# A change to a kernel

A Trainium2 kernel in raw Bass. Each change is traced through the code before it is run; then its result is given, and at the end why.

## The inputs

From the reference program:

~~~python
D_MODEL = 1024
BATCH = 1
SEQ = 512
DEPTH = 2
N_META = 16
N_EVEN = (DEPTH + 1) // 2
N_ODD = DEPTH // 2
LRU_WIDTH = D_MODEL // 2
LRU_HEADS = 4
LRU_HEAD_DIM = LRU_WIDTH // LRU_HEADS
CONV_WIDTH = 4
LRU_C = 8.0
MLA_HEADS = 8
MLA_NOPE = 64
MLA_ROPE = 32
MLA_V = 64
MLA_Q_RANK = D_MODEL // 4
MLA_KV_RANK = D_MODEL // 8
ATTN_BLOCK = 128
EVEN_IN = 2 * LRU_WIDTH + MLA_Q_RANK + MLA_KV_RANK + MLA_ROPE
EVEN_MIX = LRU_WIDTH + MLA_HEADS * MLA_V
RET_HEADS = 4
RET_QK_DIM = D_MODEL // RET_HEADS
RET_V_DIM = 2 * RET_QK_DIM
RET_CHUNK = 128
RET_IN = 2 * RET_HEADS * RET_QK_DIM + 2 * RET_HEADS * RET_V_DIM
RET_MIX = RET_HEADS * RET_V_DIM
D_FF = 4 * D_MODEL
ROPE_BASE = 10000.0
DN_ALPHA = (2 * DEPTH) ** 0.25
DN_BETA = (8 * DEPTH) ** -0.25
EPS = 1e-5
NEG_INF = -1e30
N_MIXERS = 2
N_CONV_LAYERS = (DEPTH + N_MIXERS - 1) // N_MIXERS
N_ATTN_LAYERS = DEPTH // N_MIXERS
CONV_WIDTH_2 = 3
N_HEADS = 16
KV_LATENT = 128
N_IDX_HEADS = 8
IDX_DIM = 64
TOPK_MAX = 256
def setup_inputs(seed=0):
    out = dict(first_inputs(seed))
    for name, value in second_inputs(seed + 1).items():
        if name != "x":
            out[name + "_2"] = value
    return out
def setup_inputs(seed=0):
    import zlib
    import numpy as np
    out = dict(_drawn_inputs(seed))
    spreads = {}
    factors = {'ev_b_rg_a': 8.0,
     'ev_b_rg_x': 8.0,
     'ev_q_norm_g': 8.0,
     'ev_kv_norm_g': 8.0,
     'kv_norm_g_2': 8.0,
     'kidx_ln_g_2': 8.0,
     'kidx_ln_b_2': 8.0,
     'router_bg_2': 8.0,
     'router_be_2': 7.974}
    for name, (base, spread) in spreads.items():
        noise = np.random.default_rng([zlib.crc32(name.encode()), seed]).standard_normal(out[name].shape)
        drawn = base * np.exp(spread * noise) if base else spread * noise
        out[name] = __import__('jax').numpy.asarray(drawn.astype(out[name].dtype))
    for name, factor in factors.items():
        out[name] = (out[name] * factor).astype(out[name].dtype)
    return out
~~~

## The kernel

This version passes the check below. Parts that the changes do not touch are left out, as marked.

~~~python
import math
from contextlib import ExitStack, nullcontext
import numpy as np
import concourse.bass as bass
from concourse import mybir
F = mybir.dt.float32
FR = mybir.dt.float32r
U = mybir.dt.uint32
I = mybir.dt.int32
ALU = mybir.AluOpType
ACT = mybir.ActivationFunctionType
AX = mybir.AxisListType.X
T1 = 528
T2 = 512
# ... lines 15 to 30 left out
class Signal:
# ... lines 32 to 35 left out
    def mark(self, *keys, by=1):
        self.n += by
        for k in keys:
            self.at[k] = self.n
        return self.sem, by
# ... lines 41 to 45 left out
    def __getitem__(self, key):
        return self.sem, self.at.get(key, 0)
# ... lines 48 to 60 left out
class Engine:
# ... lines 62 to 66 left out
    def wait_ge(self, sem, n):
        if not self.real or self.seen.get(sem.name, 0) >= n:
            return
        assert n > 0, sem.name
        self.e.wait_ge(sem, n)
        self.seen[sem.name] = n
# ... lines 73 to 76 left out
    def act(self, o, i, fn, scale=1.0, bias=0.0, acc=None):
        if acc is None:
            return self.e.activation(o, i, fn, bias=bias, scale=scale)
        return self.e.activation(o, i, fn, bias=bias, scale=scale, accum_out=acc)
# ... lines 81 to 86 left out
    def ts(self, o, a, s1, s2, op0, op1=None):
        if op1 is None:
            return self.e.tensor_scalar(o, a, s1, None, op0)
        return self.e.tensor_scalar(o, a, s1, s2, op0, op1)
    def stt(self, o, a, s, b, op0, op1):
        return self.e.scalar_tensor_tensor(out=o, in0=a, scalar=s, in1=b, op0=op0, op1=op1)
# ... lines 93 to 104 left out
class Ring:
    def __init__(self, places, where, emptied):
        self.places = places
        self.holder = [None] * len(places)
        self.n = 0
        self.where = where
        self.emptied = emptied
    def take(self, e, key):
        i = self.n % len(self.places)
        self.n += 1
        if self.holder[i] is not None:
            self.emptied(e, self.holder[i])
        self.holder[i] = key
        self.where[key] = self.places[i]
        return self.places[i]
    def drain(self, e):
        for i, key in enumerate(self.holder):
            if key is not None:
                self.emptied(e, key)
            self.holder[i] = None
def program(nc, A, out):
    ctx = ExitStack()
    with ctx:
# ... lines 128 to 143 left out
        tmpA = sb("tmpA", [128, 6, T1])
# ... lines 145 to 149 left out
        ps = ctx.enter_context(nc.psum_tensor("ps", [128, 4096], F))
# ... lines 151 to 174 left out
        def split(u, T, p0=0, p1=128):
            if T == T1:
                return [(u[p0:p1, 512 * a:512 * a + 264], 264 * a, 264 * a + 264) for a in range(2)]
            return [(u[p0:p1, 0:T2], 0, T2)]
        def whole(u, T, p0=0, p1=128):
            if T == T1:
                return halves(u[p0:p1, :])[:, :, 0:264]
            return u[p0:p1, 0:T2]
# ... lines 183 to 193 left out
        Bd = nc.dram_tensor("bias_rows", (16, 640), F, kind="Internal").ap()
# ... lines 195 to 201 left out
        tb_in = [signal(f"tb{i}_in") for i in range(4)]
# ... lines 203 to 211 left out
        dve_init, dve_lru, dve_ln, dve_soft, dve_rot, dve_ret, dve_rows, dve_dsa, dve_route, dve_moe = (
            signal("dve_" + n) for n in
            ("init", "lru", "ln", "soft", "rot", "ret", "rows", "dsa", "route", "moe"))
        act_lru, act_ln, act_soft, act_ret, act_rows, act_dsa, act_moe = (
            signal("act_" + n) for n in ("lru", "ln", "soft", "ret", "rows", "dsa", "moe"))
        pool_lru, pool_ln, pool_rot, pool_rows, pool_moe = (
# ... lines 218 to 221 left out
        every += [const_in, vrow_in, x_in, rope_in, gate_in, grow_in, rot_in, decay_in, gb_in, bias_in, norm_in,
# ... lines 223 to 225 left out
                  act_dsa, act_moe, pool_lru, pool_ln, pool_rot, pool_rows, pool_moe]
        U_ = {}
        def emptied(e, key):
# ... lines 229 to 233 left out
        C8 = [(256 * i, 256) for i in range(8)]
        CX = [(512, 256), (768, 256), (1024, 256), (1280, 128), (0, 256), (256, 256)]
        CC = [(c + 256 * j, 256) for j in range(4) for c in (1024, 2048, 0)]
        LOADS = []
# ... lines 238 to 251 left out
        def need_mlp(l):
            for hf in range(2):
                need(A["mlp_w1"][l], 0, 8, [(2048 * hf + c, n) for c, n in C8])
# ... lines 255 to 277 left out
        need(W_AT, 0, 8, [(2432, 256)] + C8)
# ... lines 279 to 283 left out
        def load(e, n):
            srcs, _ = LOADS[n]
# ... lines 286 to 317 left out
        def split_lo(e):
            p = e.part
            if p == len(PARTS):
                return
            e.part += 1
            hi, lo = halves_of(p)
            e.wait_ge(*w_hi[p])
            e.tt(lo, part_view(p), hi.bitcast(F), ALU.subtract).then_inc(*w_lo.mark(p))
        def dense(e, stage, cols, K, rhs, T, units):
# ... lines 327 to 330 left out
            def by_upper(p, k, kg, u):
                xh, _, ev, _ = rhs(kg + k)
# ... lines 333 to 336 left out
            def by_lower(p, k, kn, kg, u, key):
                _, xl, _, ev = rhs(kg + k)
# ... lines 339 to 376 left out
        def dense_all(*a):
            for _ in dense(*a):
                pass
# ... lines 380 to 411 left out
        def start_act(e):
            e.wait_ge(*dve_init["vrow"])
            r = 0
            for name, n in VROWS:
                a = A[name]
                a = a if len(a.shape) == 2 else a[0]
                if name == "ev_conv_w" or name == "conv_k_2":
                    src = a.rearrange("w (r c) -> (w r) c", c=128)
                else:
                    src = a.rearrange("l (r c) -> (l r) c", c=128)
                e.dma(vrow[r:r + n, :], src).then_inc(*vrow_in.land("all"))
# ... lines 423 to 425 left out
            for f in range(8):
# ... lines 427 to 432 left out
                emptied(e, ("x", f))
                e.acp(HS[:, 0, f, :], hT[:, f, :]).then_inc(*x_hi.mark(("x", f)))
            e.wait_ge(*dve_emptied["vt"])
        def start_dve(e):
# ... lines 437 to 439 left out
            e.mset(tmpA[:, :, :], 0.0).then_inc(*dve_init.mark("tmp"))
            e.wait_ge(*const_in["all"])
            for f in range(8):
                if f == 5:
                    split_lo(e)
                    split_lo(e)
# ... lines 446 to 478 left out
        S, Q, SQ0, SQ1, MU, RS = (tmpA[:, i, :] for i in range(6))
# ... lines 480 to 499 left out
        def even_pe(e, units):
            units.drain(e)
            main, side = (Ring([PS[i] for i in x], U_, emptied) for x in ((0, 1), (2, 3)))
            for m in dense(e, "win", CX[:4], 8, even_x, T1, main):
# ... lines 504 to 512 left out
            for m in dense(e, "win", CX[4:], 8, even_x, T1, main):
# ... lines 514 to 528 left out
        def rms_act(e, what):
            srcs, n = RMS[what]
            for i, x in enumerate(srcs):
# ... lines 532 to 534 left out
                emptied(e, ("win", (8, 9, 10)[(what == "kv") * 2 + i]))
# ... lines 536 to 538 left out
            e.act(halves(MU), whole(U_["rms", what], T1), ACT.Sqrt, scale=1.0 / n, bias=eps5).then_inc(
                *act_emptied.mark(("rms", what)))
        def even_act(e):
            e.act(sm[:, 12:16], lam, ACT.Abs).then_inc(*act_lru.mark())
            e.wait_ge(*act_lru.now)
            e.act(sm[:, 12:16], sm[:, 12:16], ACT.Exp, scale=-1.0).then_inc(*act_lru.mark())
            e.wait_ge(*act_lru.now)
            e.act(sm[:, 12:16], sm[:, 12:16], ACT.Ln, bias=1.0).then_inc(*act_lru.mark("gam"))
            for m in range(4, 11):
# ... lines 548 to 562 left out
                if m == 10:
                    for c in range(4):
                        e.wait_ge(*dve_lru["d", c])
                        e.act(RG[:, c, :], RG[:, c, :], ACT.Sqrt, scale=-1.0).then_inc(*act_lru.mark(("mult", c)))
# ... lines 567 to 580 left out
        def even_dve(e):
            e.ts(sm[:, 16:20], lam, 0.0, 8.0, ALU.min, ALU.mult).then_inc(*dve_lru.mark())
            e.wait_ge(*act_lru["gam"])
            e.wait_ge(*dve_lru.now)
            e.stt(gam, sm[:, 12:16], -8.0, sm[:, 16:20], ALU.mult, ALU.add).then_inc(*dve_lru.mark("gam"))
            for m in range(4, 11):
                split_lo(e)
# ... lines 588 to 591 left out
                if m < 8:
                    c = m - 4
                    cw = [vec("ev_conv_w", 4 * j + c) for j in range(4)]
                    emptied(e, ("win", m))
                    e.wait_ge(*pool_lru["pad"])
                    e.ts(XC[:, c, :], pR[:, c, 0:T1], cw[0], vec("ev_conv_b", c), ALU.mult, ALU.add).then_inc(
                        *dve_lru.mark())
                    for j in range(1, 4):
                        e.wait_ge(*dve_lru.now)
                        e.stt(XC[:, c, :], pR[:, c, j:j + T1], cw[j], XC[:, c, :], ALU.mult, ALU.add).then_inc(
                            *dve_lru.mark(("conv", c)))
                if 5 <= m < 9:
                    c = m - 5
                    e.wait_ge(*act_emptied["r", c])
                    e.ts(RG[:, c, :], RG[:, c, :], gam[:, c:c + 1], None, ALU.mult).then_inc(*dve_lru.mark(("a", c)))
                if m == 9:
                    for c in range(4):
# ... lines 609 to 613 left out
                        e.stt(RG[:, c, :], XC[:, c, :], 1.0, RG[:, c, :], ALU.add, ALU.mult).then_inc(
# ... lines 615 to 619 left out
            for m in range(4):
                split_lo(e)
                if m == 0:
                    e.wait_ge(*act_emptied["rms", "q"])
                    e.recip(RS, MU).then_inc(*dve_lru.mark())
                    for i in range(2):
                        e.wait_ge(*dve_lru.now)
                        e.stt(pQ[:, i, :], pQ[:, i, :], vec("ev_q_norm_g", i), RS, ALU.mult, ALU.mult).then_inc(
                            *dve_lru.mark(("pQ", i)))
                if m == 1:
# ... lines 630 to 633 left out
                    e.stt(pKV, pKV, vec("ev_kv_norm_g", 0), RS, ALU.mult, ALU.mult).then_inc(*dve_lru.mark("pKV"))
# ... lines 635 to 674 left out
        OT = tmpA[:, 0:5, 0:512]
        rots = (tmpA[0:96, 5, :], P0[0:96, 0, :])
# ... lines 677 to 685 left out
        def mla_pe(e, units):
# ... lines 687 to 711 left out
            kb = Ring([PS[0], PS[1]], U_, emptied)
            tb = Ring([BANK[4], BANK[5]], U_, emptied)
            ob = Ring([BANK[6], BANK[7]], U_, emptied)
            for x in range(-3, 40):
                if x + 3 < 40:
                    h, i, t0, tn, n = qblock(x + 3)
                    u = kb.take(e, ("s", x + 3))
# ... lines 719 to 725 left out
                if 0 <= x + 1 < 40:
                    h, i, t0, tn, n = qblock(x + 1)
                    u = tb.take(e, ("pt", x + 1))
# ... lines 729 to 733 left out
                if x >= 0:
                    h, i, t0, tn, n = qblock(x)
                    if i == 0:
                        u_o = ob.take(e, ("o", h))
# ... lines 738 to 746 left out
                if x > 10 and x % 10 == 1:
                    turn_out_pe(e, kb, x // 10 - 1)
            turn_out_pe(e, kb, 3)
            kb.drain(e)
            tb.drain(e)
            ob.drain(e)
        def turn_out_pe(e, kb, f):
            u = kb.take(e, ("out", f))
# ... lines 755 to 758 left out
            kb.n += 1
        def mla_act(e):
# ... lines 761 to 765 left out
            for x in range(-3, 40):
                if 0 <= x + 2 < 40:
# ... lines 768 to 772 left out
                    e.act(P0[0:tn, (x + 2) % 3, 0:n], U_["s", x + 2][0:tn, 0:n], ACT.Exp, scale=SC96, bias=negm,
# ... lines 774 to 792 left out
        def mla_dve(e):
# ... lines 794 to 809 left out
            for x in range(-3, 40):
                if 0 <= x + 2 < 40:
# ... lines 812 to 819 left out
                    e.ts(negm, negm, -SC96, None, ALU.mult).then_inc(*dve_soft.mark(("max", x + 2)))
# ... lines 821 to 825 left out
                if x >= 0 and x % 5 == 4:
# ... lines 827 to 829 left out
                    for j in range(5):
# ... lines 831 to 833 left out
                        e.ts(OT[0:jn, j, 64 * h:64 * h + 64], u[0:jn, 64 * j:64 * j + 64], sm[0:jn, c:c + 1], None,
# ... lines 835 to 850 left out
        def sum_dve(e, stage, m, alpha):
            x = hT[:, m, :]
            e.wait_ge(*summed[stage, m])
            e.stt(fit(x, T1), fit(x, T1), alpha, whole(U_[stage, m], T1), ALU.mult, ALU.add).then_inc(
# ... lines 855 to 915 left out
        def ln_dve(e, l):
# ... lines 917 to 927 left out
            e.ts(sq, sq, 0.0, 1e-5, ALU.max, ALU.add).then_inc(*dve_ln.mark())
# ... lines 929 to 931 left out
            for i, (t0, tn) in enumerate(TT):
                e.ts(SQ0[:, t0:t0 + tn], ident[:, 128 - tn:128], rs[:, i:i + 1], None, ALU.mult).then_inc(
# ... lines 934 to 940 left out
            for m in range(8):
# ... lines 942 to 946 left out
                e.stt(halves(x), halves(x), vec(g + "_g", 8 * c + m), whole(U_["rs", l], T1), ALU.mult,
# ... lines 948 to 959 left out
        def mlp_pe(e, units, l):
            for hf in range(2):
                dense_all(e, ("w1", l), [(2048 * hf + 256 * i, 256) for i in range(8)], 8, ln_x(2 * l), T1, units)
                dense_all(e, ("w2", l, hf), C4, 16, half_x(l, hf), T1, units)
            ln_pe(e, units, 2 * l + 1)
        def mlp_act(e, l):
            for hf in range(2):
                for m in ups(hf):
# ... lines 968 to 972 left out
                    e.act(halves(x), whole(U_[("w1", l), m], T1), ACT.Relu).then_inc(*act_emptied.mark((("w1", l), m)))
# ... lines 974 to 980 left out
        def out_splits(e, split, m):
            for _ in range(1 if m % 2 else 3):
                split(e)
        def mlp_dve(e, l):
            for hf in range(2):
                for m in ups(hf):
                    i, x = m % 16, (MU, RS)[m % 2]
                    split_lo(e)
# ... lines 989 to 991 left out
                for m in range(8):
                    out_splits(e, split_lo, m)
# ... lines 994 to 1002 left out
        def out0_pe(e, units):
            dense_all(e, ("out", 0), C4, 8, mix0_x, T1, units)
# ... lines 1005 to 1010 left out
        def out0_dve(e):
            for m in range(8):
                split_lo(e)
# ... lines 1014 to 1024 left out
        vT = tmpA[:, 0:4, :]
        ta0, ta1 = tmpA[:, 4, :], tmpA[:, 5, :]
# ... lines 1027 to 1042 left out
        def ret_pe(e, units):
            for h in range(4):
                for n, m in enumerate(dense(e, "od", qk_cols(h), 8, ln_x(1), T1, units)):
                    if n == 2 and h > 0:
                        ret_norm_pe(e, units, h - 1)
                dense_all(e, "od", vg_cols(h), 8, ln_x(1), T1, units)
                for i, (t0, tn) in enumerate(TT):
                    u = units.take(e, ("vt", h, i))
                    for f in range(4):
                        emptied(e, ("od", 16 + 4 * h + f))
# ... lines 1053 to 1063 left out
                for f in range(4):
                    u = units.take(e, ("o", h, f))
                    for i in range(5):
                        emptied(e, ("vt", h, i))
# ... lines 1068 to 1076 left out
            dense_all(e, ("out", 1), C4, 16, mix1_x, T1, units)
# ... lines 1078 to 1087 left out
        def ret_scaled_act(e, h):
            e.wait_ge(*normed["ret", h])
            e.act(halves(ta0), whole(U_["rms", h], T1), ACT.Sqrt, scale=1.0 / 512, bias=eps5).then_inc(
# ... lines 1091 to 1146 left out
        def ret_dve(e):
            for h in range(4):
                for n, m in enumerate(tiles(qk_cols(h))):
                    split_lo(e)
# ... lines 1151 to 1162 left out
                for z in (0, 2):
                    x1, x2 = qk[:, z, :], qk[:, z + 1, :]
                    m = (2 * h if z == 0 else 8 + 2 * h)
                    emptied(e, ("od", m))
# ... lines 1167 to 1169 left out
                    emptied(e, ("od", m + 1))
# ... lines 1171 to 1176 left out
                for m in tiles(vg_cols(h)):
                    split_lo(e)
# ... lines 1179 to 1185 left out
                for j, (j0, jn) in enumerate(TT):
                    e.wait_ge(*scored["ret", h, j])
                    e.wait_ge(*decay_in[h])
                    e.stt(sT[0:jn, j, j0:T1], U_["s", h, j][0:jn, j0:T1], 1.0 / 16.0, Dt[0:jn, 0:T1 - j0], ALU.mult,
# ... lines 1190 to 1200 left out
            for m in range(8):
                out_splits(e, split_lo, m)
# ... lines 1203 to 1239 left out
        def backwards(a):
            (p, _), (_, n) = a.ap
# ... lines 1242 to 1244 left out
        def rows_x(l):
            if l == 0:
                return lambda k: (HS[:, 0, k, 16:T1], HS[:, 1, k, 16:T1], x_hi["ln", 3, k], x_lo_pool["ln", 3, k])
            return lambda k: (HS[:, 0, k, 16:T1], HS[:, 1, k, 16:T1], x_hi["rows", k], x_lo["rows", k])
        def proj_pe(e, units, l, K, rhs):
            def turn(m):
                u = units.take(e, ("turn", l, m))
                emptied(e, (("proj", l), m))
                for t in range(4):
                    q = e.tp(u[:, 128 * t:128 * t + 128], tmpA[:, m % 2, 128 * t:128 * t + 128], ident)
                q.then_inc(*turned.mark(("turn", l, m)))
            for m in dense(e, ("proj", l), C4, K, rhs, T2, units):
# ... lines 1257 to 1259 left out
        def proj_act(e, l, K):
            for m in range(8):
# ... lines 1262 to 1268 left out
                e.acp(tmpA[:, m % 2, 0:512], U_[("proj", l), m][:, 0:512]).then_inc(*act_emptied.mark((("proj", l), m)))
        def proj_dve(e, l, K):
            def add(m):
# ... lines 1272 to 1276 left out
                else:
                    e.wait_ge(*pool_rows["x", 1, 3])
                e.stt(x, x, ALPHA, U_["turn", l, m][:, 0:512].rearrange("p (a b) -> p a b", a=4), ALU.mult,
# ... lines 1280 to 1284 left out
            for m in range(8):
                if K == 16:
                    out_splits(e, split_lo, m)
                else:
                    split_lo(e)
# ... lines 1290 to 1304 left out
        def centre_dve(e, t, key):
# ... lines 1306 to 1309 left out
            if t % 2 == 0:
                e.ts(X[:, t, :], X[:, t, :], mv[:, 0:1], rs, ALU.subtract, ALU.mult).then_inc(
                    *dve_rows.mark(("centred", key, t)))
            else:
                e.stt(mv[:, 0:1], mv[:, 0:1], -1.0, rs, ALU.mult, ALU.mult).then_inc(*dve_rows.mark(("shift", key, t)))
        def centre_act(e, t, key):
            st, mv, rs = stats(t)
            if t % 2:
                e.wait_ge(*dve_rows["shift", key, t])
                e.act(X[:, t, :], X[:, t, :], ACT.Identity, scale=rs, bias=mv[:, 0:1]).then_inc(
# ... lines 1320 to 1336 left out
        def turn_act(e, key, parts):
            for f in range(1, 8, 2):
                g, b = factors(key, f)
                e.wait_ge(*turned["x", key, 3, f])
                e.act(xT(f), turn_bank(key, f), ACT.Identity, scale=g, bias=b).then_inc(
                    *act_emptied.mark(("bank", key, f // 2), ("xT", key, f)))
            if parts:
                for f in range(8):
                    emptied(e, ("xT", key, f))
                    e.acp(HS[:, 0, f, 16:T1], xT(f)).then_inc(*x_hi.mark(("rows", f)))
        def turn_dve(e, key, parts):
            for f in range(0, 8, 2):
                g, b = factors(key, f)
                e.wait_ge(*turned["x", key, 3, f])
                e.ts(xT(f), turn_bank(key, f), g, b, ALU.mult, ALU.add).then_inc(
# ... lines 1352 to 1357 left out
        def turn_pool(e, key):
# ... lines 1359 to 1361 left out
            for t in range(4):
# ... lines 1363 to 1365 left out
                e.tt(x, x, GB[:, 0, :], ALU.mult).then_inc(*pool_rows.mark())
                e.wait_ge(*pool_rows.now)
                e.tt(x, x, GB[:, 1, :], ALU.add).then_inc(*pool_rows.mark(("x",) + (KEYN[key],) + (t,)))
# ... lines 1369 to 1392 left out
        def bias_row():
            return tmpA[:, 0, 288:360]
        def finish_sp(e, l):
# ... lines 1396 to 1401 left out
            else:
                load_gb(e, (1, 0), pool_rows["x", 1, 3])
# ... lines 1404 to 1408 left out
        def conv_pe(e, units):
            dense_all(e, "conv", CC, 8, rows_x(0), T2, units)
# ... lines 1411 to 1417 left out
                        q = e.tp(u[:, 128 * f:128 * f + 128], hT[:, 4 * hf + f, 16 + 128 * t:144 + 128 * t], ident)
                    q.then_inc(*turned.mark(("rows", t, hf)))
            proj_pe(e, units, 0, 8, conv_y)
            finish_pe(e, units, 0)
        def conv_act(e):
            for m in CMS:
                i = m % 2
                split_hi(e)
                if 8 <= m < 16:
                    e.wait_ge(*summed["conv", m])
                    if m >= 10:
                        e.wait_ge(*dve_emptied["conv", m + 6])
                    e.acp(tmpA[:, i, 0:512], U_["conv", m][:, 0:512]).then_inc(*act_emptied.mark(("conv", m)))
                if m < 8:
                    e.wait_ge(*dve_emptied["conv", m])
                    e.acp(YS[:, 0, m, 0:512], tmpA[:, 2 + i, 0:512]).then_inc(*x_hi.mark(("conv", m)))
            e.wait_ge(*dve_emptied["vt2"])
            for t in range(4):
                e.wait_ge(*turned["rows", t, 1])
                e.acp(X[:, t, 512:1024], U_["rows", t, 1][:, 0:512]).then_inc(*act_emptied.mark(("rows", t, 1)))
            proj_act(e, 0, 8)
            finish_act(e, 0)
        def conv_dve(e):
            for m in CMS:
                i = m % 2
                split_lo(e)
                v = tmpA[:, 2 + i, 0:512]
                if m >= 16:
                    f = m - 16
                    e.wait_ge(*summed["conv", m])
                    e.wait_ge(*act_emptied["conv", m - 8])
                    e.wait_ge(*pool_rows["pad"])
                    e.tt(ub[:, i, 2:514], tmpA[:, i, 0:512], U_["conv", m][:, 0:512], ALU.mult).then_inc(
                        *dve_emptied.mark(("conv", m)))
                    e.wait_ge(*dve_emptied["conv", m])
                    if f >= 2:
                        e.wait_ge(*x_lo["conv", f - 2])
                    e.ts(v, ub[:, i, 0:512], vec("conv_k_2", f), None, ALU.mult).then_inc(*dve_rows.mark())
                    for j in (1, 2):
                        e.wait_ge(*dve_rows.now)
                        e.stt(v, ub[:, i, j:j + 512], vec("conv_k_2", 8 * j + f), v, ALU.mult, ALU.add).then_inc(
                            *dve_rows.mark(("conv", f)))
                if m < 8:
                    e.wait_ge(*summed["conv", m])
                    e.wait_ge(*dve_rows["conv", m])
                    e.tt(v, v, U_["conv", m][:, 0:512], ALU.mult).then_inc(*dve_emptied.mark(("conv", m)))
                    e.wait_ge(*x_hi["conv", m])
                    e.tt(YS[:, 1, m, 0:512], v, YS[:, 0, m, 0:512].bitcast(F), ALU.subtract).then_inc(
                        *x_lo.mark(("conv", m)))
            e.wait_ge(*turned["vt2"])
            e.cp(VT2, U_["vt2"][:, 0:64]).then_inc(*dve_emptied.mark("vt2"))
            e.ts(r64, iota[:, 0:64], -1.0, 64.0, ALU.mult, ALU.add).then_inc(*dve_rows.mark())
            e.ts(r8, iota[:, 0:8], -1.0, 8.0, ALU.mult, ALU.add).then_inc(*dve_rows.mark())
            for t in range(4):
                e.wait_ge(*turned["rows", t, 0])
                e.cp(X[:, t, 0:512], U_["rows", t, 0][:, 0:512]).then_inc(*dve_emptied.mark(("rows", t, 0)))
            proj_dve(e, 0, 8)
            finish_dve(e, 0)
        def conv_pool(e):
            e.wait_ge(*summed[("w2", 1, 1), 7])
            e.mset(ub[:, :, 0:2], 0.0).then_inc(*pool_rows.mark("pad"))
            finish_pool(e, 0)
        ar.at = base - 2048
        oB = ar.take(8, 512)
        oT = [hT[:, k, 0:512] for k in range(8)] + [oB[:, k, :] for k in range(8)]
        madd = ar.take(4, 512)
        ckvT = ar.take(512)
        ckv = ar.take(4, 128)
        kix = ar.take(4, 72)
        kT = ar.take(512)
        G3 = ar.take(256)
        qi = ar.take(4, 512)
        scs = [None] + [ar.take(128 * (i + 1)) for i in range(1, 4)]
# ... lines 1491 to 1501 stand in the diff
            us = [units.take(e, (key, i)) for i in range(2)]
            v = view_of(named[load_key], n, 8)
            e.wait_ge(*loaded(named[load_key]))
            for t in range(4):
                o = us[t // 2][:, 512 * (t % 2):512 * (t % 2) + n]
                for k in range(8):
                    if t == 0:
                        emptied(e, ("xT", key[1], k))
                    q = e.mm(o, xT(k)[:, 128 * t:128 * t + 128], v[:, k, :], k == 0, k == 7)
                q.then_inc(*summed.mark((key, t), *([load_key] if t == 3 else [])))
        def tok_out(key, t, n):
            return U_[key, t // 2][:, 512 * (t % 2):512 * (t % 2) + n]
        KV = ("kv", (0, 1))
        def dsa_pe(e, units):
            tok_pe(e, units, KV, 200, "kv")
            dense_all(e, "qi", [(2176, 256), (2432, 256)], 8, rows_x(1), T2, units)
            u = units.take(e, "kvt")
            for t in range(4):
                e.wait_ge(*dve_dsa["ckv", t])
                q = e.tp(u[:, 128 * t:128 * t + 128], ckv[:, t, :], ident)
            q.then_inc(*turned.mark("ckv"))
            for t in range(4):
                e.wait_ge(*dve_dsa["kix", t])
                q = e.tp(u[0:64, 512 + 128 * t:640 + 128 * t], kix[:, t, 0:64], ident)
            q.then_inc(*turned.mark("kix"))
# ... lines 1527 to 1549 stand in the diff
                    e.wait_ge(*act_emptied["q", h])
                    e.wait_ge(*act_dsa["ckvT"])
                    e.mm(u[:, 0:n], oT[h][:, 128 * r:128 * r + 128], ckvT[:, 0:n], True, True).then_inc(
                        *scored.mark(("dsa", x + 3)))
                if 0 <= x + 1 < 64:
                    r = (x + 1) % 4
                    u = tb.take(e, ("dp", x + 1))
                    e.wait_ge(*dve_dsa["p", x + 1])
                    for j in range(r + 1):
                        q = e.tp(u[:, 128 * j:128 * j + 128], P[:, (x + 1) % 3, 128 * j:128 * j + 128], ident)
                    q.then_inc(*turned.mark(("dp", x + 1)))
                if x >= 0:
                    h, r = x // 4, x % 4
                    if r == 0:
                        u_o = ob.take(e, ("do", h))
                    e.wait_ge(*act_emptied["dp", x])
                    for j in range(r + 1):
# ... lines 1567 to 1586 stand in the diff
                o = tok_out(KV, t, 200)
                ss, rs = sm[:, 160 + t:161 + t], sm[:, 168 + t:169 + t]
                e.wait_ge(*summed[KV, t])
                e.acp(ckv[:, t, :], o[:, 0:128]).then_inc(*act_dsa.mark(("ckv", t)))
                e.acp(kix[:, t, :], o[:, 128:200]).then_inc(*act_emptied.mark((KV, t // 2), ("kix", t)))
                e.wait_ge(*act_dsa["ckv", t])
                e.act(scs[1][:, 0:128], ckv[:, t, :], ACT.Square, acc=ss).then_inc(*act_dsa.mark(("ss", t)))
                e.wait_ge(*act_dsa["ss", t])
                e.act(rs, ss, ACT.Sqrt, scale=1.0 / 128, bias=eps6).then_inc(*act_dsa.mark(("rs", t)))
                e.wait_ge(*dve_dsa["var", t])
                e.act(sm[:, 184:185], sm[:, 183:184], ACT.Sqrt, bias=eps5).then_inc(*act_dsa.mark(("krs", t)))
            for m in range(17, 21):
                split_hi(e)
                if m % 2:
                    e.wait_ge(*summed["qi", m])
                    e.acp(qi[:, m - 17, :], U_["qi", m][:, 0:512]).then_inc(*act_emptied.mark(("qi", m)))
            e.wait_ge(*turned["ckv"])
            e.acp(ckvT, U_["kvt"][:, 0:512]).then_inc(*act_dsa.mark("ckvT"))
            e.wait_ge(*turned["kix"])
            e.acp(kT[0:64, :], U_["kvt"][0:64, 512:1024]).then_inc(*act_dsa.mark())
            e.acp(kT[64:128, :], U_["kvt"][0:64, 512:1024]).then_inc(*act_emptied.mark("kvt"))
# ... lines 1608 to 1626 stand in the diff
                    mx, den, inv = soft_cols(x + 2)
                    e.wait_ge(*dve_dsa["max", x + 2])
                    e.act(p, p, ACT.Exp, bias=mx, acc=den).then_inc(*act_dsa.mark(("exp", x + 2)))
                if 0 <= x + 1 < 64:
                    n = 128 * ((x + 1) % 4 + 1)
                    e.wait_ge(*turned["dp", x + 1])
                    if x + 1 >= 2:
                        e.wait_ge(*weighed["dsa", x - 1])
                    e.acp(PTd[:, (x + 1) % 2, 0:n], U_["dp", x + 1][:, 0:n]).then_inc(*act_emptied.mark(("dp", x + 1)))
                if x >= 0 and x % 4 == 3:
                    e.wait_ge(*weighed["dsa", x])
                    e.acp(oT[x // 4], U_["do", x // 4][:, 0:512]).then_inc(*act_emptied.mark(("do", x // 4)))
            e.wait_ge(*act_emptied["do", 15])
            for k in range(16):
                e.acp((HS, YS)[k // 8][:, 0, k % 8, 0:512], oT[k]).then_inc(*x_hi.mark(("dsa", k)))
            proj_act(e, 1, 16)
            finish_act(e, 1)
        def soft_cols(x):
            c = 192 + 4 * (x % 3)
            return sm[:, c:c + 1], sm[:, c + 1:c + 2], sm[:, c + 2:c + 3]
        def dsa_dve(e):
            for t in range(4):
                rs, k = sm[:, 168 + t:169 + t], kix[:, t, 0:64]
                st, mv = sm[:, 176:182], sm[:, 182:184]
                e.wait_ge(*act_dsa["rs", t])
                e.recip(rs, rs).then_inc(*dve_dsa.mark())
                e.wait_ge(*dve_dsa.now)
                e.wait_ge(*norm_in["g"])
                e.stt(ckv[:, t, :], ckv[:, t, :], rs, G3[:, 0:128], ALU.mult, ALU.mult).then_inc(
                    *dve_dsa.mark(("ckv", t)))
                e.wait_ge(*act_emptied["kix", t])
                if t > 0:
                    e.wait_ge(*act_dsa["krs", t - 1])
                e.e.bn_stats(st, k).then_inc(*dve_dsa.mark())
                e.wait_ge(*dve_dsa.now)
                e.e.bn_aggr(mv, st).then_inc(*dve_dsa.mark(("var", t)))
                e.wait_ge(*act_dsa["krs", t])
                e.recip(sm[:, 185:186], sm[:, 184:185]).then_inc(*dve_dsa.mark())
                e.wait_ge(*dve_dsa.now)
                e.ts(k, k, mv[:, 0:1], sm[:, 185:186], ALU.subtract, ALU.mult).then_inc(*dve_dsa.mark())
                e.wait_ge(*dve_dsa.now)
                e.tt(k, k, G3[:, 128:192], ALU.mult).then_inc(*dve_dsa.mark())
                e.wait_ge(*dve_dsa.now)
                e.tt(k, k, G3[:, 192:256], ALU.add).then_inc(*dve_dsa.mark(("kix", t)))
                w = kix[:, t, 64:72]
                e.ts(w, w, 8.0 ** -0.5, None, ALU.mult).then_inc(*dve_dsa.mark(("w", t)))
            for m in range(17, 21):
                split_lo(e)
                if m % 2 == 0:
# ... lines 1676 to 1700 stand in the diff
                    e.wait_ge(*dve_dsa.now)
                    e.e.match_replace(wk[:, 0:n], m8, src[:, 0:n], SENT).then_inc(*dve_dsa.mark())
                    e.wait_ge(*dve_dsa.now)
                    src = wk
# ... lines 1705 to 1720 stand in the diff
                    p = P[:, (x + 2) % 3, 0:n]
                    mx, den, inv = soft_cols(x + 2)
                    e.wait_ge(*scored["dsa", x + 2])
                    e.wait_ge(*tb_in[h % 4][h])
                    if x + 2 >= 3:
                        e.wait_ge(*turned["dp", x - 1])
                    e.stt(p, U_["ds", x + 2][:, 0:n], SC128, backwards(TB[:, h % 4, 0:n]), ALU.mult, ALU.add).then_inc(
                        *dve_emptied.mark(("ds", x + 2)))
                    e.wait_ge(*dve_emptied["ds", x + 2])
                    e.e.tensor_tensor_reduce(p, p, madd[:, r, 0:n], 1.0, SENT, ALU.add, ALU.max, mx).then_inc(
                        *dve_dsa.mark())
                    e.wait_ge(*dve_dsa.now)
                    e.ts(mx, mx, -1.0, None, ALU.mult).then_inc(*dve_dsa.mark(("max", x + 2)))
                if 0 <= x + 1 < 64:
                    p = P[:, (x + 1) % 3, 0:128 * ((x + 1) % 4 + 1)]
                    mx, den, inv = soft_cols(x + 1)
                    e.wait_ge(*act_dsa["exp", x + 1])
                    e.recip(inv, den).then_inc(*dve_dsa.mark())
                    e.wait_ge(*dve_dsa.now)
                    e.ts(p, p, inv, None, ALU.mult).then_inc(*dve_dsa.mark(("p", x + 1)))
            for k in range(16):
                e.wait_ge(*x_hi["dsa", k])
                H_ = (HS, YS)[k // 8]
                e.tt(H_[:, 1, k % 8, 0:512], oT[k], H_[:, 0, k % 8, 0:512].bitcast(F), ALU.subtract).then_inc(
                    *x_lo.mark(("dsa", k)))
            proj_dve(e, 1, 16)
            finish_dve(e, 1)
        def dsa_pool(e):
            for h in range(16):
                i = h % 4
                src = bass.AP(Bd.tensor, 640 * h, [[1, 128], [1, 512]])
                e.wait_ge(*lut_out["all"])
                e.wait_ge(*dve_rows["y1", (0, 1), 3])
                if h >= 4:
                    e.wait_ge(*dve_emptied["ds", 4 * (h - 4) + 3])
                e.dma(TB[:, i, :], src).then_inc(*tb_in[i].land(h))
            finish_pool(e, 1)
        def dsa_sp(e):
            e.wait_ge(*dve_rows["y1", (0, 1), 3])
            e.dma(G3[:, 0:128], spread(A["kv_norm_g_2"], 0, 128)).then_inc(*norm_in.land())
            e.dma(G3[:, 128:192], spread(A["kidx_ln_g_2"], 0, 64)).then_inc(*norm_in.land())
            e.dma(G3[:, 192:256], spread(A["kidx_ln_b_2"], 0, 64)).then_inc(*norm_in.land("g"))
        ar.at = base
        xg = ar.take(NG, 512)
        xgT = ar.take(2, 4, 128)
        hs = ar.take(2, 256)
        hhT = ar.take(2, 2, CAP)
        yy = ar.take(3, 512)
        ovw = ar.take(3, 2048)
        ar.at = base
        yl = ar.take(6, 1024)
        YL = [(yl[:, 2 * t, :], yl[:, 2 * t + 1, :]) for t in range(3)] + [(HX[:, 0:1024], HX[:, 1024:2048])]
        flat = tmpA[:, :, :].rearrange("p a b -> p (a b)")
        at = [0]
        def tk(n):
            v = flat[:, at[0]:at[0] + n]
            at[0] += n
            assert at[0] <= 6 * T1
            return v
        lg = tk(4 * 72).rearrange("p (a b) -> p a b", a=4)
        bb = tk(72)
        em, big, E_ = tk(256), tk(512), tk(512)
        Es = tk(256).rearrange("p (a b) -> p a b", a=4)
        cum = tk(320).rearrange("p (a b) -> p a b", a=5)
        ext, inc, ovb, jk = tk(64), tk(64), tk(64), tk(64)
        Pk, Bk = big[:, 0:256].rearrange("p (a b) -> p a b", a=2), em[:, 0:2 * NB].rearrange("p (a b) -> p a b", a=2)
        g8, oh, x8 = tk(32), tk(32), tk(32)
        m1, m2, gv, ev_, gs, t4, x4 = (tk(4) for _ in range(7))
        eif, pos, ovk, qv = (tk(8) for _ in range(4))
        bl = tk(8)
        idv, idw, idx_ = tk(NB), tk(NB), tk(NB)
        oe = tk(16)
        ig = smu[:, 32:32 + NB]
# ... lines 1794 to 1825 left out
        def moe_load(e, l, n):
# ... lines 1827 to 1835 left out
            if c == 2:
                src, dst = W.rearrange("(p o) n -> p o n", o=2), v.rearrange("p (o n) -> p o n", o=2)
            else:
                src, dst = W.rearrange("(h p o) n -> p h (o n)", h=2, o=4), v.rearrange("p (h n) -> p h n", h=2)
            e.dma(dst, src).then_inc(*wsignal(l, n).land(("moe", l, n)))
# ... lines 1841 to 1846 left out
        def route_pe(e, units, l):
# ... lines 1848 to 1855 left out
            u = units.take(e, ("idx", l))
            for c in range(8):
                e.wait_ge(*dve_route["onehot", l, c])
                e.mm(u[:, 0:NB], Pk[:, c % 2, :], Bk[:, c % 2, :], c == 0, c == 7).then_inc(*ranked.mark(("idx", l, c)))
        def turn_rows(e, units, key, src):
            v = src.rearrange("s (p o) -> s o p", o=4)
# ... lines 1862 to 1875 left out
        def turn_h(e, units, key, src):
            v = src[CAP:2 * CAP, :].rearrange("s (p o) -> s o p", o=2)
# ... lines 1878 to 1922 left out
        def moe_act(e, l):
# ... lines 1924 to 1927 left out
            for x in range(-1, 65):
# ... lines 1929 to 1940 left out
                if x == 2:
                    for t in range(4):
                        e.wait_ge(*rows_out[l])
                        e.wait_ge(*pool_rows["x", 2 * l, 3])
                        e.act(X[:, t, :], X[:, t, :], ACT.Identity, scale=ALPHA).then_inc(*act_moe.mark(("alpha", l)))
# ... lines 1946 to 1952 left out
        def route_dve(e, l):
# ... lines 1954 to 1982 left out
            e.ts(g8, oh, -SENT, SENT, ALU.mult, ALU.add).then_inc(*step.mark())
# ... lines 1984 to 1989 left out
            for k, mk in enumerate((m1, m2)):
# ... lines 1991 to 2000 left out
                e.ts(eif[:, 4 * k:4 * k + 4], ev_, -1.0, 64.0, ALU.mult, ALU.add).then_inc(*step.mark())
                e.wait_ge(*step.now)
                if k == 0:
                    e.stt(em, ek_, SENT, em, ALU.mult, ALU.add).then_inc(*step.mark())
# ... lines 2005 to 2013 left out
            e.ts(ext, cnt, float(CAP), None, ALU.is_gt).then_inc(*step.mark())
            for i in range(2, 512 // CAP):
                e.wait_ge(*step.now)
                e.stt(ext, cnt, float(CAP * i), ext, ALU.is_gt, ALU.add).then_inc(*step.mark())
# ... lines 2018 to 2031 left out
            e.ts(qv, pos, float(CAP), None, ALU.is_ge).then_inc(*step.mark())
            for i in range(2, 512 // CAP):
                e.wait_ge(*step.now)
                e.stt(qv, pos, float(CAP * i), qv, ALU.is_ge, ALU.add).then_inc(*step.mark())
            e.wait_ge(*step.now)
            e.stt(pos, qv, -float(CAP), pos, ALU.mult, ALU.add).then_inc(*step.mark())
            e.wait_ge(*step.now)
            e.stt(bl, ovk, 63.0, qv, ALU.add, ALU.add).then_inc(*step.mark())
# ... lines 2040 to 2042 left out
            e.ts(qv, qv, 1.0, None, ALU.min).then_inc(*step.mark())
# ... lines 2044 to 2048 left out
            for c in range(8):
                if c >= 2:
                    e.wait_ge(*ranked["idx", l, c - 2])
                e.ts(Pk[:, c % 2, :], slot_of, pos[:, c:c + 1], None, ALU.is_equal).then_inc(*step.mark())
                e.ts(Bk[:, c % 2, :], iota[:, 0:NB], bl[:, c:c + 1], aid[:, c:c + 1], ALU.is_equal, ALU.mult).then_inc(
                    *step.mark(("onehot", l, c)))
            e.wait_ge(*ranked["idx", l, 7])
            e.cp(idv, U_["idx", l][:, 0:NB]).then_inc(*dve_emptied.mark(("idx", l)))
            e.wait_ge(*dve_emptied["idx", l])
            e.ts(idw, idv, 0.0, BIG + 1.0, ALU.is_equal, ALU.mult).then_inc(*step.mark())
            e.wait_ge(*step.now)
            e.stt(idv, idv, -1.0, idw, ALU.add, ALU.add).then_inc(*step.mark())
            e.wait_ge(*step.now)
            e.ts(idx_, idv, 512.0, -512.0, ALU.is_ge, ALU.mult).then_inc(*step.mark())
# ... lines 2063 to 2065 left out
            e.ts(idx_, idx_, 2.0, half, ALU.mult, ALU.add).then_inc(*step.mark())
            e.wait_ge(*step.now)
            e.cp(ig, idx_).then_inc(*step.mark(("ig", l)))
            e.ts(idw, idv, 2.0, half, ALU.mult, ALU.add).then_inc(*step.mark())
# ... lines 2070 to 2072 left out
            e.ts(t4, x4, 1.0, None, ALU.add).then_inc(*step.mark())
# ... lines 2074 to 2079 left out
        def over_step(e, l, j):
            step = dve_moe
            if j < NOV:
                e.ts(jk, ovb, float(j), None, ALU.is_le).then_inc(*step.mark())
                e.wait_ge(*step.now)
                e.stt(jk, inc, float(j), jk, ALU.is_gt, ALU.mult).then_inc(*step.mark())
# ... lines 2086 to 2123 left out
        def scatter(e, src, b):
            return e.e.indirect_dma_start(Yh, bass.IndirectOffsetOnAxis(ap=isc[:, b:b + 1], axis=0), src, None,
                                          bounds_check=2047, oob_is_err=False)
        def moe_pool(e, l):
            for t in range(4):
                e.wait_ge(*pool_rows["x", 2 * l, t])
# ... lines 2130 to 2167 left out
        def over_sp(e, l, j):
# ... lines 2169 to 2171 left out
            for c in range(3):
                W = EW[l][c][bass.ds(x, 1), :, :] if e.real else EW[l][c][0:1, :, :]
# ... lines 2174 to 2179 left out
        def over_pe(e, l, j):
            units = Ring(PS, U_, emptied)
# ... lines 2182 to 2228 left out
        def combine_dve(e, l, last):
# ... lines 2230 to 2242 left out
            for t in range(4):
                e.wait_ge(*y_in[t][l])
                e.stt(X[:, t, :], YL[t][0], wt[:, t:t + 1], X[:, t, :], ALU.mult, ALU.add).then_inc(*dve_rows.mark())
                e.wait_ge(*dve_rows.now)
                e.stt(X[:, t, :], YL[t][1], wt[:, 4 + t:5 + t], X[:, t, :], ALU.mult, ALU.add).then_inc(
# ... lines 2248 to 2255 left out
        def combine_sp(e, l):
# ... lines 2257 to 2264 left out
            load_gb(e, (l, 1), pool_rows["x", 2 * l, 3])
        PS = [ps[:, 1024 * i:1024 * i + 1024] for i in range(4)]
        BANK = [ps[:, 512 * i:512 * i + 512] for i in range(8)]
        def tensor(e):
            units = Ring(PS, U_, emptied)
# ... lines 2270 to 2311 left out
        def pool(e):
# ... lines 2313 to 2325 left out
            for t in range(3):
                e.wait_ge(*dve_rows["g", t])
                e.tt(X[:, t, :], X[:, t, :], GB[:, 1, :], ALU.add).then_inc(*pool_rows.mark(("out", t)))
        def sync(e):
# ... lines 2330 to 2347 left out
            for t in range(4):
                e.wait_ge(*(pool_rows if t < 3 else dve_rows)["out", t])
# ... lines 2350 to 2357 left out
        def _(e):
            tensor(Engine(e, True))
        @block.scalar
        def _(e):
            scalar(Engine(e, True))
        @block.vector
        def _(e):
            vector(Engine(e, True))
        @block.gpsimd
        def _(e):
            pool(Engine(e, True))
        @block.sync
        def _(e):
# ... lines 2371 to 2432 left out
~~~

## The check

Each version is built for the chip and then run in the instruction-level simulator with its race detector on. The run must end, and the outputs must be finite and agree with the reference within bounds. A version can fail by a data race, a semaphore race, a deadlock, NaN or inf, wrong values, a read of memory that it has not written, or a refusal by the build. The simulator fills memory that was never written with NaN and refuses most reads of bytes that still belong to an earlier tile.

## Change 1, to the kernel above

~~~diff
--- before.py
+++ after.py
@@ -1491,11 +1491,11 @@
         wk = tmpA[:, 2, 0:512]
         m8 = ar.take(8)
         TB = ar.take(4, 512)
-        rl = (tmpA[:, 0, 0:512], tmpA[:, 1, 0:512])
+        rl = [tmpA[:, i, 0:512] for i in (0, 1, 3, 4, 5)]
         P, PTd = tmpA[:, 0:3, 0:512], tmpA[:, 3:5, 0:512]
         SC128 = 128.0 ** -0.5
-        AHEAD = 7
-        QROUNDS = {1 + AHEAD * hp: hp for hp in range(8) if 1 + AHEAD * hp <= 48}
+        QROUNDS = (9, 10, 13, 20, 23, 27, 33, 36, 39, 42, 45)
+        BEFORE = {1: 0, 2: 4, 3: 8}
         def kv_tok(k):
             return xT(k)
         def tok_pe(e, units, key, n, load_key):
@@ -1527,23 +1527,23 @@
             e.wait_ge(*act_emptied["kvt"])
             for i in range(4):
                 emptied(e, ("qi", 17 + i))
+            heads = dense(e, "q", C8, 8, rows_x(1), T2, units)
+            done = 0
             for i in range(1, 4):
+                while done < BEFORE[i]:
+                    done = next(heads) + 1
                 n = 128 * (i + 1)
                 for h in range(8):
                     p = 64 * (h % 2)
                     u = units.take(e, ("idx", i, h))
                     e.mm(u[:, 0:n], qi[p:p + 64, h // 2, 128 * i:128 * i + 128], kT[p:p + 64, 0:n], True,
                          True).then_inc(*scored.mark(("idx", i, h)))
-            for hp in range(HPS):
-                dense_all(e, "q", [(256 * hp, 256)], 8, rows_x(1), T2, units)
+            for _ in heads:
+                pass
             units.drain(e)
-            kb, tb, ob, qb = (Ring([BANK[i], BANK[i + 1]], U_, emptied) for i in (0, 2, 4, 6))
-            hp = HPS
+            kb, tb, ob = (Ring([BANK[i], BANK[i + 1]], U_, emptied) for i in (0, 2, 4))
             for x in range(-3, 64):
                 if x + 3 < 64:
-                    if hp < 8 and (x + 3) % 8 == 4:
-                        dense_all(e, "q", [(256 * hp, 256)], 8, rows_x(1), T2, qb)
-                        hp += 1
                     h, r = (x + 3) // 4, (x + 3) % 4
                     n = 128 * (r + 1)
                     u = kb.take(e, ("ds", x + 3))
@@ -1567,20 +1567,20 @@
                         q = e.mm(u_o[:, 128 * r:128 * r + 128], ckv[:, j, :], PTd[:, x % 2, 128 * j:128 * j + 128], j == 0,
                                  j == r)
                     q.then_inc(*weighed.mark(("dsa", x)))
-            for r_ in (kb, tb, ob, qb):
+            for r_ in (kb, tb, ob):
                 r_.drain(e)
             proj_pe(e, units, 1, 16, dsa_y)
             finish_pe(e, units, 1)
-        HPS = len(QROUNDS)
         def dsa_y(k):
             H_ = (HS, YS)[k // 8]
             return H_[:, 0, k % 8, 0:512], H_[:, 1, k % 8, 0:512], x_hi["dsa", k], x_lo["dsa", k]
-        def project_act(e, hp):
-            for m in (2 * hp, 2 * hp + 1):
+        def project_act(e, ms):
+            for m in ms:
                 split_hi(e)
                 e.wait_ge(*summed["q", m])
                 if m == 0:
                     e.wait_ge(*summed["kv"])
+                    e.wait_ge(*pool_rows["x", 1, 3])
                 e.acp(oT[m], U_["q", m][:, 0:512]).then_inc(*act_emptied.mark(("q", m)))
         def dsa_act(e):
             for t in range(4):
@@ -1608,19 +1608,14 @@
             for i in range(1, 4):
                 n = 128 * (i + 1)
                 for h in range(8):
+                    y = 8 * i + h
                     e.wait_ge(*scored["idx", i, h])
-                    if (i, h) >= (1, 2):
-                        e.wait_ge(*dve_dsa["rl", (8 * i + h - 2) // 8, (h - 2) % 8])
-                    e.act(rl[h % 2][:, 0:n], U_["idx", i, h][:, 0:n], ACT.Relu, scale=0.125).then_inc(
+                    if y >= 13:
+                        e.wait_ge(*dve_dsa["rl", (y - 5) // 8, (y - 5) % 8])
+                    e.act(rl[y % 5][:, 0:n], U_["idx", i, h][:, 0:n], ACT.Relu, scale=0.125).then_inc(
                         *act_emptied.mark(("idx", i, h)))
-            e.wait_ge(*pool_rows["x", 1, 3])
-            for hp in range(HPS):
-                project_act(e, hp)
-            hp = HPS
+                project_act(e, range(BEFORE[i], BEFORE.get(i + 1, 16)))
             for x in range(-3, 64):
-                if x + 3 < 64 and hp < 8 and (x + 3) % 8 == 4:
-                    project_act(e, hp)
-                    hp += 1
                 if 0 <= x + 2 < 64:
                     r = (x + 2) % 4
                     p = P[:, (x + 2) % 3, 0:128 * (r + 1)]
@@ -1676,25 +1671,24 @@
                     e.wait_ge(*summed["qi", m])
                     e.cp(qi[:, m - 17, :], U_["qi", m][:, 0:512]).then_inc(*dve_emptied.mark(("qi", m)))
             e.cp(madd[:, 0, 0:128], tri).then_inc(*dve_dsa.mark(("madd", 0)))
+            rounds = 0
             for i in range(1, 4):
                 n = 128 * (i + 1)
                 sc = scs[i]
                 for h in range(8):
-                    wc = kix[:, i, 64 + h:65 + h]
+                    wc, y = kix[:, i, 64 + h:65 + h], 8 * i + h
                     e.wait_ge(*act_emptied["idx", i, h])
                     if h == 0:
                         e.wait_ge(*dve_dsa["w", i])
-                        e.ts(sc[:, 0:n], rl[0][:, 0:n], wc, None, ALU.mult).then_inc(*dve_dsa.mark(("rl", i, h)))
+                        e.ts(sc[:, 0:n], rl[y % 5][:, 0:n], wc, None, ALU.mult).then_inc(*dve_dsa.mark(("rl", i, h)))
                     else:
                         e.wait_ge(*dve_dsa["rl", i, h - 1])
-                        e.stt(sc[:, 0:n], rl[h % 2][:, 0:n], wc, sc[:, 0:n], ALU.mult, ALU.add).then_inc(
+                        e.stt(sc[:, 0:n], rl[y % 5][:, 0:n], wc, sc[:, 0:n], ALU.mult, ALU.add).then_inc(
                             *dve_dsa.mark(("rl", i, h)))
                 e.wait_ge(*dve_dsa["rl", i, 7])
                 e.tt(sc[:, n - 128:n], sc[:, n - 128:n], tri, ALU.add).then_inc(*dve_dsa.mark(("sc", i)))
-            rounds = 0
-            for i in range(1, 4):
-                n = 128 * (i + 1)
-                src = scs[i]
+                split_lo(e)
+                src = sc
                 e.wait_ge(*dve_dsa["sc", i])
                 for r in range(16):
                     e.e.max(m8, src[:, 0:n]).then_inc(*dve_dsa.mark())
@@ -1705,16 +1699,12 @@
                     rounds += 1
                     if rounds in QROUNDS:
                         split_lo(e)
-                        split_lo(e)
                 e.ts(madd[:, i, 0:n], wk[:, 0:n], SENT, NEG, ALU.not_equal, ALU.mult).then_inc(
                     *dve_dsa.mark(("madd", i)))
             e.wait_ge(*dve_dsa["madd", 3])
-            hp = HPS
             for x in range(-3, 64):
-                if x + 3 < 64 and hp < 8 and (x + 3) % 8 == 4:
+                if x in (0, 1):
                     split_lo(e)
-                    split_lo(e)
-                    hp += 1
                 if 0 <= x + 2 < 64:
                     h, r = (x + 2) // 4, (x + 2) % 4
                     n = 128 * (r + 1)
~~~

### Trace

1. Hunks in order:
 - `rl` becomes five rows of `tmpA` (0, 1, 3, 4, 5). `QROUNDS` becomes eleven round numbers. `BEFORE` is new.
 - `dsa_pe` makes one generator `heads` over `C8`, advanced before each index group, then finished. The ring `qb` on banks 6 and 7 goes.
 - `project_act` takes a list of tiles and gains the wait on `pool_rows["x", 1, 3]` at m = 0.
 - `dsa_act` uses slot `y % 5`, and projects after each group.
 - `dsa_dve` merges scoring and rounds per i, and moves its splits.

2. Are the split counts kept? Old DVE: `QROUNDS` held 1, 8, 15, 22, 29, 36, 43, so 14 splits, plus 2 in the attention loop: 16. New DVE: 3 (one per i), 11 (each value is at most the 48 rounds run), and 2 at x = 0, 1: 16. New ACT: range(0,4), range(4,8), range(8,16), one `split_hi` each: 16. `C8` has eight chunks of two tiles: 16 parts. The part counters therefore reach `proj` in the old state.

3. Do DVE splits come in time for the PE? `for _ in heads: pass` needs all 16 low parts before `("ds", 0)` is scored, while DVE waits for `scored["dsa", 0]` at x = -2 and makes its last two splits at x = 0 and 1. By then DVE has made 14 splits. With no lead, the PE would wait for parts 14 and 15 for ever. Is there a lead? `start_dve` makes two splits at f == 5. `even_dve` then makes 7 + 4 = 11, and `CX` holds 2+2+2+1+2+2 = 11 tiles. So the two from the start are a lead of 2. `if p == len(PARTS): return` is also the guard a lead would need at the end. MLA lines are left out, so persistence of the lead there is inferred. With lead 2, the 14 splits cover q parts 2 to 15, and the two at x = 0, 1 belong to `proj`.

4. Middle points with that lead. After scoring i = 1, DVE splits part 2, then 3, 4, 5 at rounds 9, 10, 13. ACT's `split_hi` at m = 0 makes high part 2 before it waits for `summed["q", 0]`, whose parts 0 and 1 are already split. High part 3 comes at m = 1, after q0; 4 after q1; 5 after q2. q3 needs low part 3, made at round 9, which waits only for high 3. No cycle appears. For i = 2: part 6, then 20, 23, 27 give 7, 8, 9; the PE needs up to 7 before idx(3,·). For i = 3: part 10, then 33, 36, 39, 42, 45 give 11 to 15. ACT makes high 10 to 17 at m = 8 to 15, each before a sum that needs at most part m. DVE's low 16 and 17 find their high parts ready.

5. Does `done = next(heads) + 1` count tiles? "qi" starts at column 2176 and is named 17, so m is column/128 and q yields 0 to 15. Three trips of the group loop: i = 1 draws none; i = 2 draws until m = 3; i = 3 until m = 7; the rest are 8 to 15. ACT asks for sums 0–3, 4–7, 8–15 after the same groups. This needs the yield to follow the tile's increment. The body of `dense` is left out. A yield after a wait for the next tile's low part would still be covered by the two-part lead.

6. PSUM units. The ring gives idx(1,0..7), q0..q3, idx(2,0..7), q4..q7, idx(3,0..7), q8..q15. ACT empties precisely in that order: relu of group i, then the q copies. From idx(1,4) on, each `take` waits for the holder four before, already earlier in ACT's order. Then `units.drain(e)` precedes `kb`, `tb`, `ob` on banks 0–5; nothing remains in 6 and 7. No shared bank is left unordered.

7. Slots of `rl`. y runs 8 to 31. y = 8..12 use indices 3, 4, 0, 1, 2, all distinct. y = 13 takes index 3 and waits for `dve_dsa["rl", 1, 0]`, the reader of y = 8. y = 18: (13//8, 13%8) = (1, 5), the reader of y = 13. y = 31 waits for (3, 2), y = 26. Readers use `rl[y % 5]` with the same y after `act_emptied["idx", i, h]`. At i = 2, y = 16..20 wait for y = 11..15, all of group 1, except y ≥ 21 which wait within group 2. No cyclic wait: DVE finishes group 1 without ACT's group 2.

8. Does the first write to rows 3, 4, 5 race with older users? Conv's `v` and the routing views in `flat` are DVE work mostly. DVE's `dve_emptied` for qi 17 and 19 comes after them in its program, with marks counted in order; the PE waits for it with `emptied(e, ("qi", 17 + i))`, and ACT waits for the score. The PE reads of `Pk` and `Bk` were awaited by DVE through `ranked["idx", l, 7]`. The path is closed for the printed users.

9. `wk` is row 2 and is outside `rl`, so rounds of group i may overlap ACT's relu of group i+1. Each `scs[i]` is its own take; the ACT scratch in `scs[1]` precedes the relu in ACT order and is covered by the wait on idx. In a new group, `match_replace` writes `wk` after `wait_ge(*dve_dsa.now)`, which includes the previous `madd` read. `src = sc` is set and `dve_dsa["sc", i]` awaited before the first `max`.

10. Hand-over to attention. `P` rows 0–2 are written by DVE after `dve_dsa["madd", 3]`, past every `rl` read. `PTd` rows 3, 4 are written by ACT after `turned["dp", ...]`, which follows `dve_dsa["p", ...]`. Both are ordered with the last reads.

11. Early `oT` writes. `oT[m]` for m < 8 lies on `hT`, which `xT` also reads. At m = 0 ACT awaits `summed["kv"]`, `pool_rows["x", 1, 3]` and `summed["q", 0]`; the last needs the high and low rows of every k, so DVE's split of `xT` is finished. `oB` is separate from the taken `scs`, `kix`, `qi`. The q input stays in `HS`, written only after `("do", 15)`. Pool's `x` work does not depend on any printed DVE round, so the moved wait closes.

12. Operand legality: new rows are fp32 SBUF with 512 columns, same engines. `max`, `match_replace` and `stt` keep their shapes.

13. Weighing. No fault is established. The riskiest spot is the low parts needed by tiles 14 and 15 before the first score; the two splits under `if f == 5:` close it, given the balanced counts. The riskiest new buffer access is `rl[y % 5]`, closed by the wait on `y - 5`. The remainder of doubt is the hidden body of `dense` and the weight slots. The forecast is that the version passes.

Verdict before the run: it passes the check (chance of passing: 84 in 100).

### Result

The version passed the check. It also gave the right result on a Trainium2 chip.

## Why change 1 passed

A near version deadlocked:

~~~text
DeadlockException: Deadlock detected!
simulate(): machine quiescent with 46 timeline(s) still parked — deadlock:
  core 0 I-16291: parked on SemWait { wait: SyncWait { sync_type: semaphore, id: 157, ant_name: Some("s_act_emptied"), wait_mode: sem_ge_imm, wait_value: Some(511), wait_reg: None }, receive_overhead_ns: 29 }
  core 0 
~~~

From that version to this one:

~~~diff
--- before.py
+++ after.py
@@ -1495,5 +1495,5 @@
         P, PTd = tmpA[:, 0:3, 0:512], tmpA[:, 3:5, 0:512]
         SC128 = 128.0 ** -0.5
-        QROUNDS = (9, 10, 13, 20, 23, 27, 31, 36, 39, 42, 45)
+        QROUNDS = (9, 10, 13, 20, 23, 27, 33, 36, 39, 42, 45)
         BEFORE = {1: 0, 2: 4, 3: 8}
         def kv_tok(k):
~~~

The tight place is DVE's pace inside group i = 2. Rounds 1–16, 17–32 and 33–48 belong to i = 1, 2, 3. In the index groups ACT calls `split_hi` only in `project_act`, after each group's relus. With the two-part lead, the calls for m = 4..7 make high parts 6–9, and part 10 comes at m = 8, after the relus of i = 3.

DVE makes low parts 6 (the `split_lo(e)` after scoring), 7, 8, 9 (rounds 20, 23, 27). With 33 in `QROUNDS`, low 10 comes after the i = 3 scores, which ACT's relus precede.

With 31, low 10 falls in group 2. `e.wait_ge(*w_hi[p])` then waits for high part 10. ACT must first finish idx(3, 5), y = 29, which waits for `dve_dsa["rl", 3, 0]`, a DVE instruction behind that split. Each waits on the other. The message shows a wait for `s_act_emptied` at 511; likely it is a consumer downstream of ACT's stalled relu or copies, since it names no pair. The deciding rule is in the code: an engine's queue is in order, so a split may not precede work that its high part depends on.

The trace in hindsight. Step 4 decided it: its counts place low 10 after the i = 3 scores and ACT's high 10 at m = 8. It did not state that round 33 is the first of group 3, nor that a fifth split in group 2 would close a cycle; step 13 put the main risk on tiles 14 and 15 instead. Step 8 is false in one detail: DVE copies and marks qi 18 and 20 (`if m % 2 == 0:`), while ACT marks 17 and 19. Its ordering still holds, because the PE waits for all four with `emptied(e, ("qi", 17 + i))`. The two-part lead in steps 3 and 4 rested on left-out MLA, `dense` and `split_hi` lines; steps 8 and 11 rested on left-out users and on `xT`. The pass settles the lead's sufficiency and the yield order in `dense` for this build.

To carry over. When splits are moved between another engine's work groups, count per group, not only in total: each low split needs its high part made without waiting on anything later in the splitter's own queue.
